# A change to a kernel

A Trainium2 kernel in raw Bass. Each change is traced through the code before it is run; then its result is given, and at the end why.

## The inputs

From the reference program:

~~~python
D_MODEL = 1024
BATCH = 1
SEQ = 256
DEPTH = 2
MLA_HEADS = 8
QK_NOPE_DIM = 64
QK_ROPE_DIM = 32
QK_HEAD_DIM = QK_NOPE_DIM + QK_ROPE_DIM
V_HEAD_DIM = 64
Q_LORA_RANK = 384
KV_LORA_RANK = 256
ROPE_THETA = 10000.0
Q_BLOCK = 128
RWKV_HEAD_DIM = 64
RWKV_HEADS = 4
RWKV_WIDTH = RWKV_HEADS * RWKV_HEAD_DIM
DECAY_LORA = 64
AAA_LORA = 64
GATE_LORA = 128
MV_LORA = 32
GN_EPS = 64e-5
CONV_WIDTH = 256
CONV_K = 3
D_FF = 4 * D_MODEL
N_BRANCH = 3
NORM_EPS = 1e-6
GATE_COLS = N_BRANCH * D_MODEL
MLA_COLS = Q_LORA_RANK + KV_LORA_RANK + QK_ROPE_DIM
RWKV_COLS = 3 * RWKV_WIDTH + DECAY_LORA + AAA_LORA + GATE_LORA
CONV_COLS = 3 * CONV_WIDTH
IN_COLS = GATE_COLS + MLA_COLS + RWKV_COLS + CONV_COLS
DEPTH_2 = 4
N_MIXERS = 4
N_CONV_LAYERS = (DEPTH_2 + 3) // 4
N_HGRN_LAYERS = (DEPTH_2 + 2) // 4
N_MLSTM_LAYERS = (DEPTH_2 + 1) // 4
N_SB_LAYERS = DEPTH_2 // 4
D_FF_2 = 2816
FFN_CONV = 3
CONV_WIDTH_2 = 31
HGRN_EXPAND = 128
HGRN_HEADS = D_MODEL // HGRN_EXPAND
def setup_inputs(seed=0):
    out = dict(first_inputs(seed))
    for name, value in second_inputs(seed + 1).items():
        if name != "x":
            out[name + "_2"] = value
    return out
def setup_inputs(seed=0):
    import zlib
    import numpy as np
    out = dict(_drawn_inputs(seed))
    spreads = {}
    factors = {'mla_q_a_norm': 8.0,
     'mla_kv_a_norm': 4.709,
     'mla_q_norm': 7.91,
     'mla_k_norm': 8.0,
     'rwkv_w2': 4.899,
     'rwkv_a0': 3.551,
     'rwkv_k_k': 3.542,
     'rwkv_k_a': 2.685,
     'rwkv_ln_w': 3.17,
     'rwkv_ln_b': 7.543,
     'rwkv_v_mu': 3.002,
     'rwkv_v0': 6.682,
     'ffn_conv_b_2': 6.168,
     'cc_b_pw1_2': 8.0,
     'cc_dw_b_2': 8.0,
     'cc_ln_g_2': 8.0,
     'cc_ln_b_2': 25.398,
     'cc_b_pw2_2': 8.0,
     'hg_lb_logits_2': 8.0,
     'hg_norm_g_2': 8.0,
     'ml_conv_b_2': 8.0,
     'ml_w_gates_2': 7.732,
     'ml_norm_g_2': 7.789,
     'ml_skip_2': 8.0}
    for name, (base, spread) in spreads.items():
        noise = np.random.default_rng([zlib.crc32(name.encode()), seed]).standard_normal(out[name].shape)
        drawn = base * np.exp(spread * noise) if base else spread * noise
        out[name] = jnp.asarray(drawn.astype(out[name].dtype))
    for name, factor in factors.items():
        out[name] = (out[name] * factor).astype(out[name].dtype)
    return out
~~~

## The kernel

This version passes the check below. Parts that the changes do not touch are left out, as marked.

~~~python
from contextlib import ExitStack, contextmanager
import numpy as np
import concourse.bass as bass
from concourse import mybir
F32 = mybir.dt.float32
I32 = mybir.dt.int32
F32R = mybir.dt.float32r
ALU = mybir.AluOpType
ACT = mybir.ActivationFunctionType
AX = mybir.AxisListType
P = 128
T = 256
NT = T // P
D = 1024
KD = D // P
L1 = 2
H_MLA, D_NOPE, D_ROPE, D_V = 8, 64, 32, 64
# ... lines 18 to 25 left out
F1 = 4 * D
OFF_MLA = 3 * D
# ... lines 28 to 34 left out
F2 = 2816
KF = F2 // P
TAPS_CC, TAPS_FFN, TAPS_ML = 31, 3, 4
H_HG, C_HG = 8, 32
I_ML, H_ML, D_ML = 2 * D, 4, 512
# ... lines 40 to 47 left out
TOGETHER = 4
# ... lines 49 to 65 left out
class Block:
    def __init__(self, array, lead, rows, cols, diagonal=False, pad=0, k=0):
        self.pad, self.low, self.raw, self.together = pad, 0, False, 0
# ... lines 69 to 85 left out
def with_sides(blocks, numbers):
    late = 3 * KD if blocks[1].k == 0 else 0
    out, window = list(blocks), (len(blocks) - late) / max(1, len(numbers))
    for n, number in reversed(list(enumerate(numbers))):
# ... lines 90 to 95 left out
def headwise_weights(m):
    blocks = [Block(f"ml_w_{name}_2", (0,), (m * P // 4, (m + 1) * P // 4), None, True) for name in "qkv"]
    for b in blocks:
        b.height, b.raw = P, True
    blocks[0].starts, blocks[0].together = True, 3 * P
# ... lines 101 to 106 left out
        out.append(b)
    return out
def matrix(array, lead, n_rows, columns, row0=0, step=P, pad=0):
    return [Block(array, lead, (row0 + r, row0 + min(r + step, n_rows)), [c] if isinstance(c, tuple) else c, pad=pad,
                  k=r // step)
            for c in columns for r in range(0, n_rows, step)]
def by_rounds(blocks, together=1):
    tile = -1
    for b in blocks:
        tile += b.k == 0
        b.tile = tile
    first = sorted((b for b in blocks if b.tile < together), key=lambda b: (b.k, b.tile))
    first[0].starts = True
    for b in blocks:
        if b.tile >= together and b.k == 0:
            b.starts = True
    return first + [b for b in blocks if b.tile >= together]
def tiles(start, count, width=P):
    return [(start + i * width, start + (i + 1) * width) for i in range(count)]
def turned(at):
    return [(at, at + D_ROPE), (at + D_ROPE // 2, at + D_ROPE), (at, at + D_ROPE // 2)]
def weight_order():
    g = {}
    ada = iter(range(6 * L2))
    def sides(n):
        return [next(ada) for _ in range(n)]
    for l in range(L1):
        g["mla_in", l] = by_rounds(
            matrix("w_in", (l,), D, tiles(OFF_MLA, (R_Q + R_KV) // P))
            + matrix("w_in", (l,), D, [turned(OFF_MLA + R_Q + R_KV)], pad=D_NOPE), TOGETHER)
        g["wq_b", l] = by_rounds(matrix("mla_wq_b", (l,), R_Q, [
            [(h * D_QK, h * D_QK + D_NOPE)] + turned(h * D_QK + D_NOPE) for h in range(H_MLA)]))
        g["wk_b", l] = by_rounds(matrix("mla_wkv_b", (l,), R_KV, [(h * P, h * P + D_NOPE) for h in range(H_MLA)]))
        g["wv_b", l] = by_rounds(matrix("mla_wkv_b", (l,), R_KV,
                                        [[(h * P + D_NOPE, (h + 1) * P) for h in range(H_MLA)]]))
        g["mla_o", l] = by_rounds(matrix("mla_w_o", (l,), H_MLA * D_V, tiles(0, KD)))
        kvr = OFF_RW + W_RW, OFF_RW + 2 * W_RW, OFF_RW
        lora_at = OFF_RW + 3 * W_RW
        g["rwkv_a", l] = by_rounds(
            matrix("w_in", (l,), D, tiles(lora_at, 2))
            + (matrix("rwkv_v1", (l - 1,), D, [(0, R_MV)]) if l else [])
            + matrix("w_in", (l,), D, tiles(kvr[0], 1)))
        g["w2", l] = by_rounds(matrix("rwkv_w2", (l,), R_DECAY, tiles(0, N_PAIRS)))
        g["a2", l] = by_rounds(matrix("rwkv_a2", (l,), R_AAA, tiles(0, N_PAIRS)))
        for b in g["a2", l]:
            b.low = R_DECAY
        if l:
            g["v2", l] = by_rounds(matrix("rwkv_v2", (l - 1,), R_MV, tiles(0, N_PAIRS)))
        g["g2", l] = by_rounds(matrix("rwkv_g2", (l,), R_GATE, tiles(0, N_PAIRS)))
        g["rwkv_b", l] = by_rounds(matrix("w_in", (l,), D, tiles(kvr[0] + P, 1) + tiles(kvr[1], 2) + tiles(kvr[2], 2)))
        g["conv_in", l] = by_rounds(matrix("w_in", (l,), D, [c for n in (1, 2, 0)
                                                             for c in tiles(OFF_CONV + n * D_CONV, 2)]))
        g["conv_o", l] = by_rounds(matrix("conv_w_o", (l,), D_CONV, tiles(0, KD)))
        g["rwkv_o", l] = by_rounds(matrix("rwkv_w_o", (l,), W_RW, tiles(0, KD)))
        g["gates", l] = with_sides(by_rounds([b for m in range(KD) for i in range(3)
                                              for b in matrix("w_in", (l,), D, tiles(i * D + m * P, 1))]), sides(1))
        g["w_out", l] = by_rounds(matrix("w_out", (l,), D, tiles(0, KD)))
        g["up", l] = with_sides(by_rounds(matrix("w_up", (l,), D, tiles(0, F1 // P)), TOGETHER), sides(2))
        g["down", l] = with_sides(by_rounds(matrix("w_down", (l,), F1, tiles(0, KD))), sides(3))
    for i in range(L2):
        if i == 0:
            g["pw1", i] = by_rounds([b for m in range(KD) for half in range(2)
                                     for b in matrix("cc_w_pw1_2", (0,), D, tiles(half * D + m * P, 1))], TOGETHER)
            g["pw2", i] = by_rounds(matrix("cc_w_pw2_2", (0,), D, tiles(0, KD)), TOGETHER)
        if i == 1:
            part = lambda n: matrix("hg_w_in_2", (0,), D, tiles(n * D, KD))
            g["hg_f", i] = by_rounds(part(1), TOGETHER)
            g["hg_v", i] = with_sides(by_rounds(matrix("hg_w_in_2", (0,), D, tiles(2 * D, 2, BANK))), sides(1))
            g["hg_q", i] = with_sides(by_rounds(part(0)), sides(1))
            g["hg_g", i] = by_rounds(part(3))
            g["hg_out", i] = by_rounds(matrix("hg_w_out_2", (0,), D, tiles(0, KD)))
        if i == 2:
            raw = [headwise_weights(m) for m in range(K_ML)]
            g["ml_x", i] = with_raw(by_rounds(matrix("ml_w_up_2", (0,), D, tiles(0, K_ML)), TOGETHER),
                                    {t: raw[t - ML_LAG] for t in range(ML_LAG, K_ML)})
            g["ml_z", i] = with_raw(with_sides(by_rounds(matrix("ml_w_up_2", (0,), D, tiles(I_ML, K_ML))), sides(1)),
                                    {t: raw[K_ML - ML_LAG + t] for t in range(ML_LAG)})
            g["ml_down", i] = with_sides(by_rounds(matrix("ml_w_down_2", (0,), I_ML, tiles(0, KD)), TOGETHER), sides(1))
        if i == 3:
            g["sb_qk", i] = with_sides(by_rounds(matrix("sb_w_qkv_2", (0,), D, tiles(0, 2 * KD)), TOGETHER), sides(2))
# ... lines 187 to 193 stand in the diff
    return g
def place_weights(groups):
    unit = at = 0
    units = 1
    last = None
    for blocks in groups.values():
        for b in blocks:
            if b.side:
                b.unit, units = units, units + 1
                continue
            if at + max(b.width, b.together) > UNIT:
                last.ends_unit = True
                unit, at, units = units, 0, units + 1
            b.unit, b.at = unit, at
            at += b.width
            last = b
    last.ends_unit = True
    return units
class Chunk:
    def __init__(self, index, order, first):
        self.index, self.order, self.unit, self.at, self.width, self.end = index, order, first.unit, first.at, 0, None
        self.first = first
def cut_chunks(groups):
    chunks, splits = [], []
    for name, blocks in groups.items():
        fresh, was_raw = True, False
        for b in blocks:
            if b.side:
                continue
            split = name[0] not in RAW and not b.raw
            fresh, was_raw = fresh or b.raw != was_raw, b.raw
            c = chunks[-1] if chunks else None
            if fresh or b.starts or b.unit != c.unit or b.at + b.width - c.at > CHUNK:
                c = Chunk(len(chunks), len(splits) if split else None, b)
                chunks.append(c)
                if split:
                    splits.append(c)
            fresh = False
            b.chunk, c.end, c.width = c, b, b.at + b.width - c.at
    return chunks, splits
class Columns:
    def __init__(self):
        self.n, self.at, self.parts = 0, {}, []
    def add(self, name, array, index, n, rows=P):
        self.at[name] = (self.n, n)
        self.parts.append((array, index, n, rows, self.n))
        self.n += n
def parameter_columns():
    c = Columns()
    for l in range(L1):
        c.add(("attn_norm", l), "attn_norm", (l,), KD)
        c.add(("mlp_norm", l), "mlp_norm", (l,), KD)
        c.add(("q_a", l), "mla_q_a_norm", (l,), R_Q // P)
        c.add(("kv_a", l), "mla_kv_a_norm", (l,), R_KV // P)
        c.add(("q_norm", l), "mla_q_norm", (l,), 1, "turned")
        c.add(("k_norm", l), "mla_k_norm", (l,), 1, "turned")
        c.add(("mu", l), "rwkv_mu", (l,), 8)
        for name in ("w0", "a0", "k_k", "k_a", "r_k", "ln_w", "ln_b"):
            c.add((name, l), "rwkv_" + name, (l,), N_PAIRS)
        if l:
            c.add(("v_mu", l), "rwkv_v_mu", (l - 1,), 1, R_MV)
            c.add(("v0", l), "rwkv_v0", (l - 1,), N_PAIRS)
        c.add(("conv_w", l), "conv_w", (l,), 3 * D_CONV // P)
    for i in range(L2):
        c.add(("ada_b", i), "ada_b_2", (i,), 6 * KD)
    for i in range(L2):
        for j in range(2):
            c.add(("post_g", i, j), "post_ln_g_2", (i, j), KD)
            c.add(("post_b", i, j), "post_ln_b_2", (i, j), KD)
        c.add(("ffn_w", i), "ffn_conv_w_2", (i,), TAPS_FFN * 2 * KF)
        c.add(("ffn_b", i), "ffn_conv_b_2", (i,), 2 * KF)
    c.add("b_pw1", "cc_b_pw1_2", (0,), 2 * KD)
    c.add("dw_w", "cc_dw_w_2", (0,), TAPS_CC * KD)
    c.add("dw_b", "cc_dw_b_2", (0,), KD)
    c.add("cc_g", "cc_ln_g_2", (0,), KD)
    c.add("cc_b", "cc_ln_b_2", (0,), KD)
    c.add("b_pw2", "cc_b_pw2_2", (0,), KD)
    c.add("lb", "hg_lb_logits_2", (), L2 * KD)
    c.add("hg_norm", "hg_norm_g_2", (0,), 1)
    c.add("ml_w", "ml_conv_w_2", (0,), TAPS_ML * K_ML)
# ... lines 274 to 283 left out
def shape_constants():
# ... lines 285 to 306 left out
    half = D_ROPE // 2
    for k in range(half):
        parts["freq"][[D_NOPE + k, D_NOPE + half + k, D_QK + half + k], 0] = np.float32(ROPE_THETA ** (-(k * 2.0 / D_ROPE)))
# ... lines 310 to 319 left out
class Chip:
    def __init__(self, nc, ctx, stream, out, groups, columns, constants, n_units):
# ... lines 322 to 331 left out
        def sb_rounded_too(name, n, cuts=()):
# ... lines 333 to 335 left out
            self.rounded_tensors[t.name] = n, [
                (a, z, nc.alloc_sbuf_tensor_at(f"{name}_rounded_{a}", [P, z - a], F32R, offset=base + 4 * a))
# ... lines 338 to 352 left out
        self.psum = ctx.enter_context(nc.psum_tensor("psum", [P, 8 * BANK], F32))
        self.semaphores = Semaphores(nc, ctx)
        self.out_written = ctx.enter_context(nc.semaphore("out_written"))
        self.loaded = [ctx.enter_context(nc.semaphore(f"unit_loaded_{i}")) for i in range(RING)]
# ... lines 357 to 364 left out
    def bank(self, i, n=BANK, rows=P, at=0):
        return self.psum[0:rows, i * BANK + at:i * BANK + at + n]
# ... lines 367 to 375 left out
    def rounded(self, ap):
        pitch, parts = self.rounded_tensors[ap.tensor.name]
        row, col = divmod(ap.offset, pitch)
        a, z, tensor = next(part for part in parts if part[0] <= col < part[1])
# ... lines 380 to 382 left out
        return bass.AP(tensor=tensor, offset=row * (z - a) + col - a, ap=dims)
# ... lines 384 to 395 left out
class Weights:
    def __init__(self, chip, ctx):
        self.chip = chip
# ... lines 399 to 407 left out
        for name, blocks in chip.groups.items():
            last = [b for b in blocks if not b.side][-1].chunk
            for side in (b for b in blocks if b.side):
                for j, piece in enumerate(side.pieces()):
# ... lines 412 to 414 left out
        chip, per = self.chip, UNIT // PIECE
# ... lines 416 to 454 left out
        chip = self.chip
        for side, j, (m, _, place) in self.pieces.get(order, ()):
            if j == 0:
                chip.wait_loaded(dve, side.unit)
            lead, which = divmod(side.number, 6)
            at, col = (side.unit % RING) * UNIT + place, side.number * KD + m
            row = chip.ring[:, at:at + PIECE]
            dve.tensor_tensor_reduce(row, row, chip.silu_c[:, :], 1.0, chip.col(("ada_b", lead), which * KD + m),
                                     ALU.mult, ALU.add, chip.ada[:, col:col + 1]).then_inc(self.pieces_taken, 1)
    def wait_modulation(self, dve, i, last):
        dve.wait_ge(self.pieces_taken, (6 * i + last + 1) * KD)
class Semaphores:
    SIZE = 140
    def __init__(self, nc, ctx):
        self.all = [ctx.enter_context(nc.semaphore(f"stage_{i}")) for i in range(self.SIZE)]
        self.turn, self.last = 0, []
class Stage:
    def __init__(self, block, semaphores, busy):
        self.block, self.free, self.taken, self.busy = block, list(semaphores), [], {s.num for s in busy}
    def signals(self, *names):
        for _ in names:
            self.taken.append(self.free.pop(0))
            assert self.taken[-1].num not in self.busy
        return self.taken[len(self.taken) - len(names):]
@contextmanager
def fused(chip):
    sems = chip.semaphores
    other = sems.last
    st = Stage(None, sems.all if sems.turn == 0 else sems.all[::-1], other)
    sems.turn = 1 - sems.turn
    with chip.nc.Block(no_gpsimd_drain=True) as st.block:
        if other:
            @st.block.gpsimd
            def _(pool):
                pool.sem_clear(range(min(s.num for s in other), max(s.num for s in other) + 1))
        yield st
    sems.last = st.taken
@contextmanager
def stage(chip, *names):
    with fused(chip) as st:
        yield (st.block, *st.signals(*names))
class Chain:
    def __init__(self, eng, done):
        self.eng, self.done, self.counts = eng, done, {}
    def __call__(self, ins, done=None):
        done = done or self.done
        self.counts[done.num] = self.counts.get(done.num, 0) + 1
        ins.then_inc(done, 1)
        self.eng.wait_ge(done, self.counts[done.num])
def spread(ap, *dims):
    for _ in dims:
        ap = ap.unsqueeze(len(ap.shape))
    return ap.broadcast_to(list(ap.shape[:len(ap.shape) - len(dims)]) + list(dims))
def over(ap, n):
    ap = ap.unsqueeze(1)
    return ap.broadcast_to([ap.shape[0], n] + list(ap.shape[2:]))
class Steps(dict):
    def __init__(self, st, **given):
        super().__init__(**given)
        self.st = st
    def __missing__(self, name):
        self[name], = self.st.signals(name)
        return self[name]
def project(chip, st, name, nk, epilogue, x=None, rhs=None, per=1, x_ready=None, entry=None, after=None, free=None,
            inserts=None, depth=None):
    w, block = chip.weights, st.block
    blocks = [b for b in chip.groups[name] if not b.side and not b.raw]
    split = blocks[0].chunk.order is not None
    steps = (blocks[-1].tile + 1) // per
    most, low = {1: (4, 4), 2: (4, 0), 3: (2, 0)}[per]
    depth = depth or most
    free = free or st.signals("banks_free")[0]
    ends = [max(b.chunk.index for b in blocks if b.tile // per == i) for i in range(steps)]
    def banks(i):
        return [chip.bank(low + (i % depth) * per + j, T) for j in range(per)]
    def through(i):
        return ends[i] + 1
    @block.sync
    def _(sp):
        w.refill(sp, chip.groups[name])
    def act_step(act, step):
# ... lines 536 to 542 stand in the diff
        pe.wait_ge(upper_ready, k + 1)
        for b in group:
            if b is b.chunk.first:
                pe.wait_ge(w.lower_ready, b.chunk.order + 1)
            if k == 0 and b.tile % per == 0 and entry:
                entry(pe, b.tile // per)
            upper, lower = w.parts(b)
            out = banks(b.tile // per)[b.tile % per][0:b.width]
            pe.matmul(out, upper, x[0][:, k, :], start=(k == 0), stop=False)
            pe.matmul(out, lower, x[0][:, k, :], start=False, stop=False)
        pe.wait_ge(lower_ready, k + 1)
        for b in group:
            upper, _ = w.parts(b)
            ins = pe.matmul(banks(b.tile // per)[b.tile % per][0:b.width], upper, x[1][:, k, :], start=False,
                            stop=(k == nk - 1))
            if b is b.chunk.end:
                ins.then_inc(w.used, 1)
    @block.tensor
    def _(pe):
        for k in range(nk if together else 0):
            open_step(pe, [b for b in together if b.k == k])
        for n, b in enumerate(blocks):
            if n < len(together):
                continue
            step = b.tile // per
            if inserts and b.k == 0 and b.tile in inserts:
                inserts[b.tile](pe)
            if inserts and (b.tile, b.k) in inserts:
                inserts[b.tile, b.k](pe)
            if n == 0 or blocks[n - 1].chunk is not b.chunk:
                if split:
                    pe.wait_ge(w.lower_ready, b.chunk.order + 1)
                if not split and (n == 0 or blocks[n - 1].unit != b.unit):
                    chip.wait_loaded(pe, b.unit)
            if b.k == 0 and b.tile % per == 0:
                if step >= depth:
                    pe.wait_ge(free, step - depth + 1)
                elif entry:
                    entry(pe, step)
            if x_ready is not None and b.tile == 0:
                pe.wait_ge(x_ready, b.k + 1)
            out = banks(step)[b.tile % per][0:b.width]
            if split:
                upper, lower = w.parts(b)
                pe.matmul(out, upper, x[0][:, b.k, :], start=(b.k == 0), stop=False)
                pe.matmul(out, upper, x[1][:, b.k, :], start=False, stop=False)
                ins = pe.matmul(out, lower, x[0][:, b.k, :], start=False, stop=(b.k == nk - 1))
            else:
                ins = pe.matmul(out, chip.weight(b), rhs(step, b.k), start=(b.k == 0), stop=(b.k == nk - 1))
            if b is b.chunk.end:
                ins.then_inc(w.used, 1)
        if after:
            after(pe)
    s = Steps(st, ready=w.used, through=through, free=free, act_step=act_step, dve_step=dve_step, last=ends[-1])
    given = epilogue(block, s, banks, steps) or ""
    if "act" not in given:
        @block.scalar
        def _(act):
            for i in range(steps):
                act_step(act, i)
    if "dve" not in given:
        @block.vector
        def _(dve):
            for i in range(steps):
                dve_step(dve, i)
    return s
def store_with_act(dst):
    def epilogue(block, s, banks, steps):
        @block.scalar
        def _(act):
            for i in range(steps):
                s["act_step"](act, i)
                act.wait_ge(s["ready"], s["through"](i))
                d = dst(i)
                lo = d.base_partition()
                act.activation(d, banks(i)[0][lo:lo + d.shape[0]], ACT.Identity).then_inc(s["free"], 1)
        return "act"
    return epilogue
def keep_busy(chip, pe, n):
    for _ in range(n):
# ... lines 623 to 630 left out
def add_and_norm(chip, st, name, nk, x, gain, h, x_ready=None, entry=None):
# ... lines 632 to 641 left out
        pe.matmul(chip.bank(2, T), ones, total, start=True, stop=False)
# ... lines 643 to 708 left out
    project(chip, st, name, nk, epilogue, x=x, x_ready=x_ready, entry=entry, after=sums if gain else None)
# ... lines 710 to 840 left out
        project(chip, st, name, nk, store_with_act(dst), rhs=rhs)
# ... lines 842 to 850 left out
def mla_latents(chip, st, l, x_ready, opening=None):
# ... lines 852 to 881 left out
    project(chip, st, ("mla_in", l), KD, evict, x=h, x_ready=x_ready, after=opening and opening[3])
# ... lines 883 to 913 left out
        act.activation(rstd, chip.bank(0), ACT.Ln, bias=chip.con(("eps", RMS_EPS))).then_inc(root_ready, 1)
# ... lines 915 to 945 left out
def mla_branch(chip, l):
# ... lines 947 to 962 left out
    with fused(chip) as st:
# ... lines 964 to 988 left out
        qs = project(chip, st, ("wq_b", l), 3, queries, x=chip.split(upper[:, 0:3, :], cq), x_ready=latents_ready)
# ... lines 990 to 1013 left out
        def scores(pe, g):
# ... lines 1015 to 1021 left out
            for n, hd in enumerate(heads_of(g)):
# ... lines 1023 to 1028 left out
        blocks = chip.groups["wv_b", l]
# ... lines 1030 to 1035 left out
        def _(pe):
            ones = chip.con("ones")
            for n, part in enumerate(k_parts):
# ... lines 1039 to 1049 left out
            for n, b in enumerate(blocks):
# ... lines 1051 to 1083 left out
        def _(dve):
            w.dve(dve, v_end - 1)
            for n, part in enumerate(k_parts):
# ... lines 1087 to 1099 left out
        def _(pe):
# ... lines 1101 to 1103 left out
            def turn(g):
                pe.wait_ge(probs_ready, g + 1)
                for n, hd in enumerate(heads_of(g)):
# ... lines 1107 to 1110 left out
            def values(g):
                pe.wait_ge(turned_copied, g + 1)
                for n, hd in enumerate(heads_of(g)):
# ... lines 1114 to 1162 left out
        def _(act):
# ... lines 1164 to 1170 left out
            for g in range(n_groups):
                act.wait_ge(shifted, g + 1)
                for n, hd in enumerate(heads_of(g)):
# ... lines 1174 to 1192 left out
        project(chip, st, ("mla_o", l), n_groups, store_with_act(lambda i: oa[:, i, :]),
                x=chip.split(o_upper, o), x_ready=lower_ready, entry=banks_empty)
def rwkv_and_conv(chip, st, l):
# ... lines 1196 to 1206 left out
    inv, inv_t, half, below = (square(WORK + 12544 + 1024 * n) for n in range(4))
# ... lines 1208 to 1246 left out
    def mix(names, act_more, dve_more):
        def epilogue(block, s, banks, steps):
            @block.scalar
            def _(act):
                for i, n in enumerate(names):
# ... lines 1252 to 1260 left out
            def _(dve):
                chain = Chain(dve, s["dve_chain"])
                for i, n in enumerate(names):
# ... lines 1264 to 1288 left out
    def _(pe):
        for name, x, bank in loras:
# ... lines 1291 to 1296 left out
            for p, b in enumerate(chip.groups[name, l]):
# ... lines 1298 to 1301 left out
        for name, dst, bias, bank in [("w2", sw, "w0", 0), ("a2", a, "a0", 1)] + [("v2", share, "v0", 2)] * l:
# ... lines 1303 to 1384 left out
        pe.matmul(chip.bank(1), heads, flat(tmp), start=True, stop=True).then_inc(norms_summed, 1)
# ... lines 1386 to 1424 left out
    def _(pe):
        pe.wait_ge(gates_ready, len(loras))
        conv(pe, KD)
        for n, (left, right, need) in enumerate(((b_t, a_pad, a_ready), (k_t, a_pad, k_ready),
# ... lines 1429 to 1445 left out
        for b, part in enumerate(halves_of):
# ... lines 1447 to 1453 left out
        pe.matmul(chip.bank(7), heads, flat(tmp2), start=True, stop=True).then_inc(bonus_summed, 1)
        for n in range(1, N_LEVELS):
            for b, part in enumerate(halves_of):
# ... lines 1457 to 1475 left out
            for b, part in enumerate(halves_of):
# ... lines 1477 to 1479 left out
                for j in range(part.start, part.stop if n + 1 < N_LEVELS else part.start):
                    pe.matmul(regions(1024)[:, j, :], inv_t[:, j, :], half[:, j, :], start=True, stop=True)
                for j in range(part.start, part.stop):
                    ins = pe.matmul(regions(2048)[:, j, :], half[:, j, :], inv_t[:, j, :], start=True, stop=True)
                ins.then_inc(terms_ready, 1)
    @st.block.scalar
    def _(act):
# ... lines 1487 to 1495 left out
        for n, dst in enumerate((ak, rb, rk)):
# ... lines 1497 to 1500 left out
        for n in range(1, N_LEVELS):
            for b, part in enumerate(halves_of):
# ... lines 1503 to 1505 left out
                act.activation(half[:, part, :], regions(0)[:, part, :], ACT.Identity).then_inc(half_copied, 1)
# ... lines 1507 to 1516 left out
    def _(dve):
# ... lines 1518 to 1530 left out
        for b, part in enumerate(halves_of):
# ... lines 1532 to 1536 left out
        for b, part in enumerate(halves_of):
# ... lines 1538 to 1542 left out
        for n in range(1, N_LEVELS):
# ... lines 1544 to 1552 left out
            if n + 1 < N_LEVELS:
                for b, part in enumerate(halves_of):
                    dve.wait_ge(half_ready, 2 * n + b + 1)
                    take_below(n + 1, part)
            for b, part in enumerate(halves_of):
# ... lines 1558 to 1612 left out
        pe.matmul(chip.bank(1), heads, flat(y), start=True, stop=True).then_inc(mean_ready, 1)
        conv(pe, KD)
        pe.wait_ge(squared, 1)
        pe.matmul(chip.bank(2), heads, flat(y), start=True, stop=True).then_inc(var_ready, 1)
# ... lines 1617 to 1676 left out
        act.activation(flat(rstd), chip.bank(2), ACT.Ln, bias=chip.con(("eps", GN_EPS))).then_inc(root_ready, 1)
# ... lines 1678 to 1715 left out
    out = project(chip, st, ("conv_o", l), 2, beside_norm, x=chip.split(z_upper, z), x_ready=z_lower_ready,
# ... lines 1717 to 1719 left out
    stored = project(chip, st, ("rwkv_o", l), N_PAIRS, store_with_act(lambda i: ob[:, i, :]),
                     x=chip.split(y_upper, y), x_ready=lower_ready, entry=entry)
    return stored["free"]
def merge_branches(chip, st, l, branches_stored):
# ... lines 1724 to 1758 left out
                chain(dve.tensor_tensor(t[:, 0, :], t[:, 0, :], t[:, 1, :], ALU.add))
                dve.tensor_tensor(merged[:, i, :], t[:, 0, :], t[:, 2, :], ALU.add).then_inc(whole_ready, 1)
                if i:
                    lower_of(i - 1)
            lower_of(steps - 1)
        return "act dve"
    def banks_empty(pe, step):
        if step:
            pe.wait_ge(branches_stored, KD)
    gated = project(chip, st, ("gates", l), KD, gates, per=3, x=h, entry=banks_empty)
    def entry(pe, step):
        pe.wait_ge(gated["free"], KD if step < 2 else 1)
    inner, inner_upper = chip.place(WORK, F1 // P, T), chip.place(WORK + F1 // P * T, F1 // P, T)
    out = chip.place(H0, KD, T), chip.place(H0_LOW, KD, T)
    x_ready = add_and_norm(chip, st, ("w_out", l), KD, chip.split(merged_upper, merged),
                           lambda k: chip.col(("mlp_norm", l), k), out, x_ready=lower_ready, entry=entry)
    relu = [chip.stat[:, b * T:(b + 1) * T] for b in range(2)]
    relu_ready, whole_ready, upper_ready, inner_ready = st.signals("relu_ready", "whole_ready", "inner_upper_ready",
                                                                   "inner_ready")
    def squared_relu(block, s, banks, steps):
        @block.scalar
        def _(act):
            def upper_of(i):
                act.wait_ge(whole_ready, i + 1)
                act.activation(chip.rounded(inner_upper[:, i, :]), inner[:, i, :],
                               ACT.Identity).then_inc(upper_ready, 1)
            for i in range(steps):
                s["act_step"](act, i)
                act.wait_ge(s["ready"], s["through"](i))
                if i >= 2:
                    act.wait_ge(whole_ready, i - 1)
                act.activation(relu[i % 2], banks(i)[0], ACT.Relu).then_inc(s["free"], 1)
                if i:
                    upper_of(i - 1)
            upper_of(steps - 1)
        @block.vector
        def _(dve):
            def lower_of(i):
                dve.wait_ge(upper_ready, i + 1)
                dve.tensor_tensor(chip.rounded(inner[:, i, :]), inner[:, i, :], chip.whole(inner_upper[:, i, :]),
                                  ALU.subtract).then_inc(inner_ready, 1)
            for i in range(steps):
                s["dve_step"](dve, i)
                dve.wait_ge(s["free"], i + 1)
                dve.tensor_tensor(inner[:, i, :], relu[i % 2], relu[i % 2], ALU.mult).then_inc(whole_ready, 1)
                if i:
                    lower_of(i - 1)
            lower_of(steps - 1)
        return "act dve"
    went_up = project(chip, st, ("up", l), KD, squared_relu, x=chip.split(*out), x_ready=x_ready)
    def entry(pe, step):
        pe.wait_ge(went_up["free"], F1 // P - 3 + step)
    gain = (lambda k: chip.col(("attn_norm", l + 1), k)) if l + 1 < L1 else None
    x_ready = add_and_norm(chip, st, ("down", l), F1 // P, chip.split(inner_upper, inner), gain, out,
                           x_ready=inner_ready, entry=entry)
    if l + 1 < L1:
        mla_latents(chip, st, l + 1, x_ready)
def first_block(chip, *inputs):
    with fused(chip) as st:
        loaded = load_inputs(chip, st, *inputs)
        out = chip.place(H0, KD, T), chip.place(H0_LOW, KD, T)
        x_ready, waits = first_norm(chip, st, lambda k: chip.col(("attn_norm", 0), k), out, loaded)
        mla_latents(chip, st, 0, x_ready, conditioning(chip, st, *waits))
def first_layer(chip, l):
    mla_branch(chip, l)
    with fused(chip) as st:
        merge_branches(chip, st, l, rwkv_and_conv(chip, st, l))
SLOT = KD * T
def slot2(chip, i, *dims, at=0, rows=P):
    return chip.place(SLOT * i + at, *(dims or (KD, T)), rows=rows)
def ada_col(chip, i, which, k, n=1):
    at = (i * 6 + which) * KD + k
    return chip.ada[:, at:at + n]
def modulated(chip):
    return slot2(chip, 0), slot2(chip, 13)
CENTRE = 3
def add_and_center(chip, st, i, j, name, nk, x, x_ready=None, entry=None, bias=None):
    w, block = chip.weights, st.block
    xs = chip.x[:, :].rearrange("p (c t) -> p c t", t=T)
    squares = slot2(chip, 12)
# ... lines 1839 to 1845 stand in the diff
    first, last = (i, j) == (0, 0), (i, j) == (L2 - 1, 1)
    following = (i, 1) if j == 0 else (i + 1, 0)
    end = KD - 1
    free, bias_ready, scaled_ready, first_summed, centre_ready, centred, squared, rest_summed, squares_summed, offset_ready, \
        power_ready, offset_squared, var_ready, root_ready, recentred, normed, whole_ready, upper_ready, lower_ready = st.signals(
            "banks_free", "bias_ready", "scaled_ready", "first_summed", "centre_ready", "centred", "squared", "rest_summed",
            "squares_summed", "offset_ready", "power_ready", "offset_squared", "var_ready", "root_ready", "recentred",
            "normed", "whole_ready", "x_upper_ready", "x_lower_ready")
    def sum_first(pe):
        pe.wait_ge(first_summed, CENTRE - 1)
        pe.matmul(centre, chip.con("ones"), first_sum, start=True, stop=True).then_inc(centre_ready, 1)
    def statistics(pe):
        ones = chip.con("ones")
        pe.wait_ge(rest_summed, end - 1 - CENTRE)
        pe.matmul(offset, ones, rest_sum, start=True, stop=False)
        pe.wait_ge(squares_summed, end - 1)
        pe.matmul(power, ones, square_sum, start=True, stop=False)
        pe.wait_ge(free, KD)
        pe.matmul(offset, ones, xs[:, end, :], start=False, stop=True).then_inc(offset_ready, 1)
        pe.wait_ge(squared, KD)
        pe.matmul(power, ones, squares[:, end, :], start=False, stop=True).then_inc(power_ready, 1)
        if not last:
            keep_busy(chip, pe, 5)
    inserts = {(CENTRE + 1, 0): sum_first}
    def epilogue(block, s, banks, steps):
        @block.scalar
        def _(act):
            def scale(n):
                if n >= 2:
                    act.wait_ge(free, n - 1)
                act.activation(scaled[n % 2], xs[:, n, :], ACT.Identity, scale=ALPHA if first else x_gain[:, n:n + 1],
                               bias=x_bias[:, n:n + 1]).then_inc(scaled_ready, 1)
            def square(k):
                if k < CENTRE + 2:
                    act.wait_ge(centred, k + 1)
                else:
                    act.wait_ge(free, k + 1)
                act.activation(squares[:, k, :], xs[:, k, :], ACT.Square, scale=1.0 / 32).then_inc(squared, 1)
            if first:
                act.wait_ge(bias_ready, 1)
            scale(0)
            scale(1)
            for n in range(steps):
                if n == steps - 2 and (first or j):
                    load_roots(act)
                s["act_step"](act, n)
                if 0 < n < steps - 1:
                    scale(n + 1)
                if n == CENTRE + 2:
                    for k in range(CENTRE + 2):
                        square(k)
                if n > CENTRE + 2:
                    square(n - 1)
            w.act(act, s["last"])
            square(end)
            act.wait_ge(offset_ready, 1)
            act.activation(offset_square, offset, ACT.Square, scale=1.0 / D).then_inc(offset_squared, 1)
            act.wait_ge(var_ready, 1)
            root_of(chip, act, rstd, rstd, LN_EPS, root_ready)
            for k in range(KD):
                act.wait_ge(normed, k + 1)
                if last:
                    act.activation(xs[:, k, :], xs[:, k, :], ACT.Identity, scale=gain[:, k:k + 1],
                                   bias=shift[:, k:k + 1]).then_inc(lower_ready, 1)
                    continue
                act.activation(chip.rounded(upper[:, k, :]), xs[:, k, :], ACT.Identity, scale=h_gain[:, k:k + 1],
                               bias=h_bias[:, k:k + 1]).then_inc(upper_ready, 1)
                if k:
                    act.activation(lower[:, k, :], xs[:, k, :], ACT.Identity, scale=h_gain[:, k:k + 1],
                                   bias=h_bias[:, k:k + 1]).then_inc(whole_ready, 1)
        @block.vector
        def _(dve):
            chain = Chain(dve, s["dve_chain"])
            gates = ada_col(chip, i, 3 * j + 2, 0, KD)
            w.wait_modulation(dve, i, 3 * j + 2)
            if first:
                chain(dve.tensor_tensor(x_bias, chip.col("b_pw2", 0, KD), gates, ALU.mult), bias_ready)
            def take(n):
                dve.wait_ge(s["ready"], s["through"](n))
                dve.wait_ge(scaled_ready, n + 1)
                dve.scalar_tensor_tensor(xs[:, n, :], banks(n)[0], gates[:, n:n + 1], scaled[n % 2],
                                         ALU.mult, ALU.add).then_inc(free, 1)
            def centre_scaled(n):
                dve.wait_ge(scaled_ready, n + 1)
                chain(dve.scalar_tensor_tensor(scaled[n % 2], centre, -1.0 / (CENTRE * P), scaled[n % 2],
# ... lines 1931 to 1944 left out
            def take_centre(k):
                dve.scalar_tensor_tensor(xs[:, k, :], centre, -1.0 / (CENTRE * P), xs[:, k, :],
                                         ALU.mult, ALU.add).then_inc(centred, 1)
            def recentre(k):
                dve.scalar_tensor_tensor(xs[:, k, :], offset, -1.0 / D, xs[:, k, :], ALU.mult, ALU.add).then_inc(recentred, 1)
# ... lines 1950 to 1988 left out
            dve.tensor_tensor(rstd, power, offset_square, ALU.subtract).then_inc(var_ready, 1)
# ... lines 1990 to 2018 left out
    project(chip, st, name, nk, epilogue, x=x, x_ready=x_ready, entry=entry, after=statistics, free=free, inserts=inserts)
# ... lines 2020 to 2028 left out
def conv_ffn(chip, st, i, x_ready):
# ... lines 2030 to 2034 left out
    tap = lambda m, half, n: chip.col(("ffn_w", i), (n * 2 + half) * KF + m)
    started, gate_ready, whole_ready, upper_ready, inner_ready = st.signals(
        "conv_started", "gate_ready", "whole_ready", "inner_upper_ready", "inner_ready")
    def swiglu(block, s, banks, steps):
        @block.scalar
        def _(act):
            def start(m):
# ... lines 2042 to 2045 left out
                for half in range(2):
                    ins = act.activation(conv[b][:, half, :], banks(m)[half], ACT.Identity,
                                         scale=tap(m, half, 2), bias=chip.col(("ffn_b", i), half * KF + m))
# ... lines 2049 to 2067 left out
        def _(dve):
            chain = Chain(dve, s["dve_chain"])
            def convolve(m):
                dve.wait_ge(started, m + 1)
                for back in (1, 2):
                    for half in range(2):
                        c = conv[m % 3][:, half, :]
                        ins = dve.scalar_tensor_tensor(c[:, back:T], banks(m)[half][:, 0:T - back],
                                                       tap(m, half, 2 - back), c[:, back:T], ALU.mult, ALU.add)
                        if back == 1 and half == 1:
# ... lines 2078 to 2097 left out
    went_up = project(chip, st, ("ffn_up", i), KD, swiglu, per=2, x=h, x_ready=x_ready)
    def entry(pe, step):
        pe.wait_ge(went_up["free"], (KF - 3, KF - 2, KF, KF)[step])
    return add_and_center(chip, st, i, 1, ("ffn_down", i), KF, chip.split(inner_upper, inner), x_ready=inner_ready,
                          entry=entry)
def conformer(chip, i):
# ... lines 2104 to 2112 left out
    taps_of = lambda tiles: [(m, n) for m in tiles for n in range(TAPS_CC)]
# ... lines 2114 to 2120 left out
    half = TAPS_CC // 2
    w = chip.weights
    with fused(chip) as st:
# ... lines 2124 to 2145 left out
        def glu(block, s, banks, steps):
# ... lines 2147 to 2183 left out
            def _(dve):
# ... lines 2185 to 2208 left out
                for k in range(KD):
                    dve.scalar_tensor_tensor(conv[:, k, :], chip.bank(0, T), -1.0 / D, conv[:, k, :], ALU.mult,
# ... lines 2211 to 2224 left out
        def statistics(pe):
            taps(pe, TAPS_CC + half, 2 * TAPS_CC - half)
            ones = chip.con("ones")
            order = [m for pair in on_dve for m in pair] + list(on_pe)
            for k, m in enumerate(order):
# ... lines 2230 to 2239 left out
        project(chip, st, ("pw1", i), KD, glu, per=2, x=h, x_ready=lower_ready, after=statistics, depth=3,
                inserts={10: lambda pe: taps(pe, 0, half), 12: lambda pe: taps(pe, half, TAPS_CC - half),
                         14: lambda pe: taps(pe, TAPS_CC, half)})
# ... lines 2243 to 2268 left out
def hgrn_in(chip, st, i, x_ready):
# ... lines 2270 to 2272 left out
    v = chip.place(4 * SLOT, NT, D)
# ... lines 2274 to 2309 left out
    fs = project(chip, st, ("hg_f", i), KD, forget, x=h, x_ready=x_ready)
    blocks = [b for b in chip.groups["hg_v", i] if not b.side]
# ... lines 2312 to 2317 left out
    def _(pe):
        for at, b in enumerate(blocks):
# ... lines 2320 to 2415 left out
def hgrn(chip, i):
# ... lines 2417 to 2419 left out
    v = chip.place(4 * SLOT, NT, D)
# ... lines 2421 to 2436 left out
    both = [slice(0, H_HG), slice(H_HG, 2 * H_HG)]
# ... lines 2438 to 2442 left out
    with fused(chip) as st:
# ... lines 2444 to 2451 left out
        def _(pe):
# ... lines 2453 to 2479 left out
            for n, pair in enumerate(pairs):
# ... lines 2481 to 2489 left out
            for n, pair in enumerate(pairs):
# ... lines 2491 to 2494 left out
        def _(act):
# ... lines 2496 to 2512 left out
            for n, pair in enumerate(pairs):
                act.wait_ge(o_ready, n + 1)
                act.activation(flat(squares[:, pair, :]), chip.bank(4 + n), ACT.Square, scale=P ** -0.5).then_inc(squared, 1)
            for n, pair in enumerate(pairs):
# ... lines 2517 to 2519 left out
            for n, pair in enumerate(pairs):
                act.wait_ge(logs_ready, n + 1)
                act.activation(rstd[:, pair, :], rstd[:, pair, :], ACT.Exp, scale=-0.5).then_inc(root_ready, 1)
            for n, pair in enumerate(pairs):
# ... lines 2524 to 2526 left out
        def _(dve):
# ... lines 2528 to 2563 left out
            for n, pair in enumerate(pairs):
# ... lines 2565 to 2587 left out
def mlstm_in(chip, st, i, x_ready):
# ... lines 2589 to 2594 left out
    both, ig, fg, size, ln, g, ones_row, m_row = (row(n) for n in range(8))
# ... lines 2596 to 2612 left out
    def gate_products(pe, m):
        pe.wait_ge(qk_taken, m + 1)
        pe.wait_ge(vf_taken, m + 1)
        for n, src in enumerate((q[:, m, :], k[:, m, :], vf[m % 2])):
# ... lines 2617 to 2675 left out
    project(chip, st, ("ml_x", i), KD, convolve, x=h, x_ready=x_ready,
# ... lines 2677 to 2698 left out
    def gated(block, s, banks, steps):
        @block.scalar
        def _(act):
            def centre(n):
# ... lines 2703 to 2705 left out
            for m in range(steps):
# ... lines 2707 to 2718 left out
                if m == ML_LAG + 4:
                    act.wait_ge(mean_ready, 1)
                    centre(0)
                    centre(1)
                if m == ML_LAG + 5:
                    centre(2)
                    centre(3)
                if m == ML_LAG + 6:
                    centre(4)
                    centre(5)
# ... lines 2729 to 2737 left out
            centre(6)
            centre(7)
# ... lines 2740 to 2791 left out
def mlstm(chip, i):
# ... lines 2793 to 2806 left out
    def out(st):
# ... lines 2808 to 2812 left out
        first_chunk = next(b for b in chip.groups["ml_down", i] if not b.side).chunk.index
# ... lines 2814 to 2941 left out
def stick_breaking_in(chip, st, i, x_ready):
# ... lines 2943 to 2958 left out
    project(chip, st, ("sb_qk", i), KD, store, x=h, x_ready=x_ready)
def stick_breaking(chip, i):
# ... lines 2961 to 2963 left out
    v = chip.place(3 * SLOT, NT, D)
# ... lines 2965 to 2975 left out
    blocks = chip.groups["sb_v", i]
# ... lines 2977 to 3150 left out
def second_network(chip):
    for i, mixer in enumerate(MIXERS):
        out = mixer(chip, i)
        with fused(chip) as st:
            name, nk, x, x_ready, entry = out(st)
            x_ready = add_and_center(chip, st, i, 0, name, nk, x, x_ready=x_ready, entry=entry)
            x_ready = conv_ffn(chip, st, i, x_ready)
            if i + 1 < L2:
                MIXER_INPUTS[i + 1](chip, st, i + 1, x_ready)
def build(nc, x_in, cols_in, const_in, stream, positions, c_in, out, groups, columns, constants, n_units):
    with ExitStack() as ctx:
        chip = Chip(nc, ctx, stream, out, groups, columns, constants, n_units)
# ... lines 3163 to 3168 left out
def kernel(**inputs):
# ... lines 3170 to 3174 left out
    for blocks in groups.values():
        for b in blocks:
# ... lines 3177 to 3181 left out
            elif b.diagonal:
                for g, small in enumerate(source[b.rows[0]:b.rows[1]]):
# ... lines 3184 to 3215 left out
    return np.ascontiguousarray(got.reshape(P, KD, T).transpose(2, 1, 0)).reshape(1, T, D)
~~~

## The check

Each version is built for the chip and then run in the instruction-level simulator with its race detector on. The run must end, and the outputs must be finite and agree with the reference within bounds. A version can fail by a data race, a semaphore race, a deadlock, NaN or inf, wrong values, a read of memory that it has not written, or a refusal by the build. The simulator fills memory that was never written with NaN and refuses most reads of bytes that still belong to an earlier tile.

## Change 1, to the kernel above

~~~diff
--- before.py
+++ after.py
@@ -187,7 +187,7 @@
             g["sb_v", i] = by_rounds(matrix("sb_w_qkv_2", (0,), D, tiles(2 * D, 2, BANK)))
             g["sb_out", i] = by_rounds(matrix("sb_w_out_2", (0,), D, tiles(0, KD)), TOGETHER)
         g["ffn_up", i] = by_rounds([b for m in range(KF) for half in range(2)
-                                    for b in matrix("ffn_w_up_2", (i,), D, tiles(half * F2 + m * P, 1))], TOGETHER)
+                                    for b in matrix("ffn_w_up_2", (i,), D, tiles(half * F2 + m * P, 1))], 6)
         g["ffn_down", i] = with_sides(by_rounds(matrix("ffn_w_down_2", (i,), F2, tiles(0, KD))),
                                       sides(2 if i + 1 < L2 else 0))
     assert next(ada, None) is None
@@ -536,7 +536,8 @@
         w.act(act, ends[step] - 1)
     def dve_step(dve, step):
         w.dve(dve, ends[step] - 1)
-    together = [b for b in blocks if b.tile < TOGETHER] if isinstance(x_ready, tuple) else []
+    rounds = next(n for n, b in enumerate(blocks) if b.k)
+    together = [b for b in blocks if b.tile < rounds] if isinstance(x_ready, tuple) else []
     def open_step(pe, group):
         upper_ready, lower_ready = x_ready
         k = group[0].k
@@ -1839,7 +1840,7 @@
     upper, lower = modulated(chip)
     row = lambda n: chip.stat[:, n * T:(n + 1) * T]
     scaled, first_sum, rstd, rest_sum, square_sum, offset_square = [row(0), row(1)], row(2), row(3), row(4), row(5), row(6)
-    centre, power, offset = chip.bank(1, T), chip.bank(2, T), chip.bank(5 if j == 0 else 3, T)
+    centre, power, offset = chip.bank(1, T), chip.bank(2, T), chip.bank(6 if j == 0 else 3, T)
     gain, shift = chip.col(("post_g", i, j), 0, KD), chip.col(("post_b", i, j), 0, KD)
     h_gain, h_bias = chip.small[:, 128:128 + KD], chip.small[:, 136:136 + KD]
     x_gain, x_bias = chip.small[:, 152:152 + KD], chip.small[:, 160:160 + KD]
~~~

### Trace

1. The hunks.
 - `ffn_up` in `weight_order`: rounds of 6 tiles replace rounds of 4. This touches block order, chunk cuts and the opening PSUM banks.
 - `project`: `together` takes its size from `rounds`, the index of the first block with nonzero `k`, for every caller.
 - `add_and_center`: `offset` for `j == 0` moves from bank 5 to bank 6; for `j == 1` it stays in bank 3.

2. Does the new order agree with `rounds`? `by_rounds(..., 6)` sorts tiles 0 to 5 by `(b.k, b.tile)`: indices 0–5 have k=0, 6–11 have k=1, and 42–47 have k=7. The first nonzero `k` is at index 6, so `rounds` is 6 and `together` holds 48 blocks. The later loop skips `n < len(together)`, which is 48, and starts with tile 6, k=0. No block is repeated or lost.

3. Do other callers still get their count? Groups built with `TOGETHER` give index 4, the old constant. For `ml_x`, raw blocks are removed before the index is taken. Single-round groups give 1, used only with a tuple `x_ready`; the old code would have taken four tiles out of a tile-major list there. `next` without a default needs nk above 1. The printed project calls have nk of at least 2 (`conv_o` 2, `wq_b` 3, `rwkv_o` N_PAIRS: 256 wide in 128-row steps gives 2), so it finds one.

4. Which banks open? With `per=2`, low is 0 and depth is 4. Tiles 0–5 use banks 0–5; tile 6 begins step 3 in banks 6 and 7; step 4 waits `free >= 1` and reuses 0 and 1. Could banks 4 and 5 still hold the preceding projection? It used bank 4 + i%4, so bank 4 was last written by tile 4 and bank 5 by tile 5. `statistics` makes PE execute `pe.wait_ge(free, KD)`, and `take` increments `free` upon reading each bank. All eight reads precede the opening. That closes the reuse.

5. Could the opening overwrite `offset`? `recentre` may still read it while early upper tiles are ready. In bank 5 it would meet tile 5; bank 6 is outside the opening's 0–5. Tile 6 reaches bank 6 only after `open_step` at k=7 waits `upper_ready` 8 and `lower_ready` 8. Each normalized tile uses the recentred `xs` tile, and the ACT upper write waits `normed`. The exact recentre waits lie partly in omitted lines; the dependence places the last offset read before the last upper. Centre bank 1 and power bank 2 were already in the opening and do not move.

6. Is bank 6 free when `offset` starts? It held projection tiles 2 and 6. PE waits `rest_summed >= end - 1 - CENTRE`, or 7-1-3 = 3. Three additions combine tiles 3, 4, 5 and 6, the remaining tile 7 being multiplied directly. The third needs `xs[6]`, produced by `take(6)` from bank 6. The addition lines are left out, but the printed count matches this arithmetic. `start=True` clears bank 6 alone; bank 7, perhaps still read by `take(7)`, is untouched. The final offset matmul has `start=False` and finds its bits set.

7. `keep_busy` issues PE work after the offset is complete, and its output bank is left out. A bank 6 destination would harm the new offset, but no printed line says so. This stays an unseen risk.

8. Can chunk cuts deadlock PE? Six 128-column blocks are 768 columns, so a chunk may cross k. PE waits `lower_ready` at `b.chunk.first`, and `used` increments only in the second pass at `b.chunk.end`. If two chunks meet within one k, the later one must be split before the earlier is released. With enough split slots for all the chunks that meet within one k this moves: at each k the chunk before them has already been released. Releases keep block order, so `used` stays monotonic. CHUNK and the slot count are left out; a single slot would stall, but no line shows that.

9. Do steps wait for the right chunk? `ends` takes a maximum over actual chunk objects, so `through` follows the new cuts. All widths are 128 and the total is unchanged, so unit placement in this group keeps its size. Three finished banks pairs wait for swiglu, and step 4 still needs `free`. The tail entry is unchanged: KF=22, step 18 uses banks 4–5, and `KF - 3` = 19 confirms its release.

10. No printed line yields a fault. The riskiest access is tile 5 opening bank 5 while recentring proceeds; moving `offset` to bank 6 closes it, and `pe.wait_ge(free, KD)` closes its older contents. The remaining doubts are the split lookahead and the busy-work bank. The forecast is a pass.

Verdict before the run: it passes the check (chance of passing: 77 in 100).

### Result

The version passed the check. It also gave the right result on a Trainium2 chip.

## Why change 1 passed

A near version failed with a data race:

~~~text
PsumBankConflict: PSUM bank conflict (core 0): PE WRITE(psum) and the earlier DVE READ(psum) both use PSUM bank 5, partitions 0-31, and nothing orders them: the earlier instruction is DVE instruction #1557 and engine PE is only synchronized with DVE instructions through #1553.
[cut]
~~~

From that version to this one:

~~~diff
--- before.py
+++ after.py
@@ -1841,5 +1841,5 @@
     row = lambda n: chip.stat[:, n * T:(n + 1) * T]
     scaled, first_sum, rstd, rest_sum, square_sum, offset_square = [row(0), row(1)], row(2), row(3), row(4), row(5), row(6)
-    centre, power, offset = chip.bank(1, T), chip.bank(2, T), chip.bank(5 if j == 0 else 3, T)
+    centre, power, offset = chip.bank(1, T), chip.bank(2, T), chip.bank(6 if j == 0 else 3, T)
     gain, shift = chip.col(("post_g", i, j), 0, KD), chip.col(("post_b", i, j), 0, KD)
     h_gain, h_bias = chip.small[:, 128:128 + KD], chip.small[:, 136:136 + KD]
~~~

The riskiest place is the wider opening. With `by_rounds(..., 6)` and `rounds` equal to 6, `ffn_up` opens tiles 0 to 5 in banks 0 to 5 at `per=2`, and tile 5 first writes bank 5 at k=0 after `pe.wait_ge(upper_ready, k + 1)` with k=0 and the weight waits `pe.wait_ge(w.lower_ready, b.chunk.order + 1)`; it has not yet waited for the later input tiles. At that moment the vector engine can still be running `recentre` for later tiles, which reads `offset`. The near version kept `offset` in bank 5 for `j == 0`; its message shows a PE write to bank 5 unordered with an earlier DVE read, PE being synchronized through #1553 and the read being #1557. The read is likely a `recentre` of a later tile; the message gives no source line.

In this version `chip.bank(6 if j == 0 else 3, T)` puts `offset` outside banks 0 to 5. Bank 6 is next written by tile 6, after `open_step` at k=7 has waited for 8 upper and 8 lower parts, which depend on every recentred tile. The deciding rule comes from the message and the PSUM page of the Trainium skill: two engines must not touch one bank and quadrant unordered. Bank 5's older projection contents are covered by `pe.wait_ge(free, KD)`.

The trace in hindsight. Step 5 decided it: it set the opening's banks 0 to 5 against the `offset` reads and placed bank 6 outside them; the near version's message confirms that risk. Recounted: 6 tiles times 8 k gives 48 blocks, 7-1-3 gives 3, and 22-3 gives 19. Steps 5 and 6 rested partly on left-out recentre and addition lines, step 7 on the unseen `keep_busy` destination, and step 8 on the unseen CHUNK and slot count. The pass settles for the checker that neither the split order nor the busy work fails here; the chip run gave the right result too.

To carry over. When an opening round is widened over more PSUM banks, list every bank that the preceding stage's statistics still read after the first input tile is signalled, and check that the new tiles avoid them or wait for the last read.
